# A change to a kernel

A Trainium2 kernel in raw Bass. Each change is traced through the code before it is run; then its result is given, and at the end why.

## The inputs

From the reference program:

~~~python
D_MODEL = 1024
BATCH = 1
SEQ = 512
DEPTH = 1
HGRN_HEADS = 4
HGRN_HEAD_DIM = 128
HGRN_WIDTH = HGRN_HEADS * HGRN_HEAD_DIM
HGRN_CHUNK = 64
FOX_HEADS = 8
FOX_HEAD_DIM = 64
FOX_WIDTH = FOX_HEADS * FOX_HEAD_DIM
FOX_QBLOCK = 128
PEER_HEADS = 8
PEER_DK = 256
PEER_DK_HALF = PEER_DK // 2
N_KEYS = 128
N_EXPERTS = N_KEYS * N_KEYS
PEER_TOPK = 16
PEER_CHUNK = 128
RMS_EPS = 1e-6
_IN_SIZES = (HGRN_WIDTH, HGRN_WIDTH, HGRN_WIDTH, HGRN_WIDTH,
             FOX_WIDTH, FOX_WIDTH, FOX_WIDTH, FOX_HEADS,
             D_MODEL, D_MODEL)
IN_WIDTH = sum(_IN_SIZES)
IN_SPLITS = tuple(int(v) for v in np.cumsum(_IN_SIZES)[:-1])
kernel_name = "hgrn2_fox_gated_peer_block"
_drawn_inputs = setup_inputs
def setup_inputs(seed: int = 0) -> dict:
    key = jax.random.key(seed)
    ks = jax.random.split(key, 16)
    f32 = jnp.float32
    nrm = lambda k, shape, s: jax.random.normal(k, shape, f32) * s
    return {
        "x": nrm(ks[0], (BATCH, SEQ, D_MODEL), 1.0),
        "norm_mix_w": 1.0 + nrm(ks[1], (DEPTH, D_MODEL), 0.02),
        "w_in": nrm(ks[2], (DEPTH, D_MODEL, IN_WIDTH), D_MODEL ** -0.5),
        "hgrn_lb_logits": nrm(ks[3], (DEPTH + 1, HGRN_WIDTH), 0.5),
        "hgrn_norm_w": 1.0 + nrm(ks[4], (DEPTH, HGRN_WIDTH), 0.02),
        "fox_f_bias": 2.0 + nrm(ks[5], (DEPTH, FOX_HEADS), 0.5),
        "w_branch_hgrn": nrm(ks[6], (DEPTH, HGRN_WIDTH, D_MODEL), HGRN_WIDTH ** -0.5),
        "w_branch_fox": nrm(ks[7], (DEPTH, FOX_WIDTH, D_MODEL), FOX_WIDTH ** -0.5),
        "w_out": nrm(ks[8], (DEPTH, D_MODEL, D_MODEL), D_MODEL ** -0.5),
        "norm_ffn_w": 1.0 + nrm(ks[9], (DEPTH, D_MODEL), 0.02),
        "peer_w_q": nrm(ks[10], (DEPTH, D_MODEL, PEER_HEADS * PEER_DK), D_MODEL ** -0.5),
        "peer_sub_keys": nrm(ks[11], (DEPTH, PEER_HEADS, 2, N_KEYS, PEER_DK_HALF), PEER_DK_HALF ** -0.5),
        "peer_u": nrm(ks[12], (DEPTH, N_EXPERTS, D_MODEL), D_MODEL ** -0.5),
        "peer_v": nrm(ks[13], (DEPTH, N_EXPERTS, D_MODEL), 0.5),
        "norm_final_w": 1.0 + nrm(ks[14], (D_MODEL,), 0.02),
    }
def setup_inputs(seed=0):
    import zlib
    import numpy as np
    out = dict(_drawn_inputs(seed))
    spreads = {}
    factors = {'hgrn_norm_w': 3.012, 'norm_final_w': 2.874}
    for name, (base, spread) in spreads.items():
        noise = np.random.default_rng([zlib.crc32(name.encode()), seed]).standard_normal(out[name].shape)
        drawn = base * np.exp(spread * noise) if base else spread * noise
        out[name] = __import__('jax').numpy.asarray(drawn.astype(out[name].dtype))
    for name, factor in factors.items():
        out[name] = (out[name] * factor).astype(out[name].dtype)
    return out
~~~

## The kernel

This version passes the check below. Parts that the changes do not touch are left out, as marked.

~~~python
import concourse.bass as bass
from concourse import mybir
from contextlib import ExitStack
F32 = mybir.dt.float32
F32R = mybir.dt.float32r
BF16 = mybir.dt.bfloat16
U32 = mybir.dt.uint32
ALU = mybir.AluOpType
ACT = mybir.ActivationFunctionType
AX = mybir.AxisListType
P = 128
D = 1024
T = 512
KD = D // P
NT = T // P
# ... lines 16 to 18 left out
PH = 8
NK = 128
NC = NK
TOPK = 16
EPS = 1e-6
W = KD * P
LOWEST = -3.0e38
RAW, SPL, RING = 4, 8, 4
LEAD = 4
# ... lines 28 to 42 left out
WO0 = BR0 + KD
WQ0 = WO0 + KD
NQ = PH * 2
U0 = WQ0 + NQ
V0 = U0 + NC
# ... lines 48 to 50 left out
EV_OFFX, EV_OFFY, EV_DIAG, EV_OUT, EV = 2, 3, 9, 10, 11
# ... lines 52 to 64 left out
TB = 32
QUAD = 4
TS = 3
DT = T - P
S0 = TS * P
# ... lines 70 to 76 stand in the diff
LAST = 2
KEPT = 8
# ... lines 79 to 102 left out
def build(nc, xT, w_in, w_ff, c_head, norm_mix, lb_logits, hgrn_norm, fox_bias, w_a, w_b, w_out, norm_ffn, w_q, keys,
          u_t, u_rows, v_tab, norm_final, c_f32, c_mask, c_iota, y):
# ... lines 105 to 111 stand in the diff
    def sem(name):
        return outer.enter_context(nc.semaphore(name))
    with outer:
        raw = sb(outer, "raw", [P, RAW, W])
# ... lines 116 to 121 left out
        bank = [outer.enter_context(nc.psum_tensor(f"bank{i}", [P, T], F32)) for i in range(6)]
# ... lines 123 to 126 left out
        def spl(n, part, cols):
            s = spl_slot(n)
            return spl_a[:, part, s, cols] if s < RING else spl_b[:, part, s - RING, cols]
# ... lines 130 to 135 stand in the diff
            if n < BR0:
                return w_in[:, COLS[n]:COLS[n] + P].rearrange("(k p) c -> p k c", p=P)
            if n < WO0:
# ... lines 139 to 145 left out
            if n < V0:
                return u_t[n - U0, :, :]
# ... lines 148 to 154 stand in the diff
                dst = raw[:, s, :].rearrange("p (k c) -> p k c", k=KD)
                sp.dma_start(dst[:, 0:4, :], w_a[:, c:c + P].rearrange("(k p) c -> p k c", p=P)) \
# ... lines 157 to 162 left out
            else:
                sp.dma_start(raw[:, s, :], unit_source(n)).then_inc(unit_loaded[s], 16)
# ... lines 165 to 168 left out
        def split_hi(eng, n):
            s = n % RAW
            eng.wait_ge(unit_loaded[s], 16 * loads_before(n, s))
            if spl_before(n) is not None:
                eng.wait_ge(unit_used, last_step(spl_before(n)) + 1)
            eng.activation(spl(n, 0, slice(0, W)), raw[:, s, :], ACT.Copy).then_inc(hi_done, 1)
        def split_lo(eng, n):
            eng.wait_ge(hi_done, n + 1)
            eng.tensor_tensor(spl(n, 1, slice(0, W)), raw[:, n % RAW, :],
                              spl(n, 0, slice(0, W)).bitcast(F32), ALU.subtract).then_inc(lo_done, 1)
# ... lines 179 to 190 left out
        ctx = ExitStack()
        with ctx:
# ... lines 193 to 282 left out
            def gpsimd_mixers(pool):
# ... lines 284 to 287 left out
                pool.wait_ge(lo_done, 2)
# ... lines 289 to 300 left out
                for n in range(N_IN):
                    split_lo(pool, n + LEAD)
                    if n == FF0 + 1:
# ... lines 304 to 307 left out
                        pool.tensor_tensor(ff[:, 1, :], ff[:, 1, :], negc[:, :], ALU.add).then_inc(ff_abs, 1)
# ... lines 309 to 312 left out
                    if n == FF0 + 5:
                        pool.wait_ge(lo_done, n + LEAD + 1)
# ... lines 315 to 366 left out
            def hgrn_exp(act_e, e):
                if e >= EV * HH:
                    return
                h, kind = divmod(e, EV)
# ... lines 371 to 390 left out
            def scalar_mixers(act_e):
# ... lines 392 to 395 left out
                for k in range(KD):
# ... lines 397 to 399 left out
                    if k == 1:
# ... lines 401 to 404 left out
                        act_e.activation(spl(0, 0, half_cols[1]), raw[:, 0, half_cols[1]], ACT.Copy) \
                            .then_inc(hi_done, 1)
# ... lines 407 to 420 left out
                for n in range(N_IN):
                    if n >= EARLY and unit_of_step(n) is not None:
                        split_hi(act_e, unit_of_step(n))
                    p, part = divmod(n - FX_STEP0, 3)
# ... lines 425 to 472 left out
            def vector_mixers(dve):
# ... lines 474 to 478 left out
                for k in range(KD):
# ... lines 480 to 483 left out
                    if k == 1:
                        dve.wait_ge(first_hi, 1)
                        dve.tensor_tensor(spl(0, 1, half_cols[0]), raw[:, 0, half_cols[0]],
                                          spl(0, 0, half_cols[0]).bitcast(F32), ALU.subtract).then_inc(first_lo, 1)
# ... lines 488 to 512 left out
                def pre1(e):
# ... lines 514 to 523 left out
                    dve.tensor_tensor(o[:, :, 0, :], mid, c[:, :, 0, :], ALU.subtract).then_inc(hg_diff, 1)
# ... lines 525 to 549 left out
                def post(e):
                    h, kind = divmod(e, EV)
# ... lines 552 to 583 left out
                for n in range(N_IN):
                    pr = pbank(n)
                    if n - 3 in ON_STEP:
                        h = ON_STEP.index(n - 3)
                        dve.wait_ge(on_mm, h + 1)
                        dve.tensor_scalar(cum[:, h, :], mean_bank(h), 1.0 / P, EPS,
                                          ALU.mult, ALU.add).then_inc(on_mean, 1)
# ... lines 591 to 598 left out
                    if n == N_IN - 1:
                        for k in range(KD):
                            dve.wait_ge(ab_hi, k + 1)
                            dve.tensor_tensor(abs_[:, 1, k, :], ab[:, k, :], abs_[:, 0, k, :].bitcast(F32),
                                              ALU.subtract).then_inc(ab_lo, 1)
# ... lines 604 to 629 left out
                    if HF0 < n <= HQ0:
                        f = n - 1
                        dve.wait_ge(f_sig, f + 1)
                        dve.tensor_scalar(cum[:, f, :], kk[:, f, :], lbt[:, 5, f:f + 1], lbt[:, 4, f:f + 1],
                                          ALU.mult, ALU.add).then_inc(f_ready, 1)
# ... lines 635 to 657 left out
                    if n == FF0 + 5:
                        dve.wait_ge(ff_log, 1)
                        dve.tensor_tensor_scan(negc[:, :], ff[:, 1, :], ff[:, 0, :], 0.0,
                                               ALU.mult, ALU.subtract).then_inc(ff_scan, 1)
# ... lines 662 to 666 left out
                    p, part = divmod(n - FX_STEP0, 3)
# ... lines 668 to 686 left out
            def tensor_mixers(pe):
                def project(n):
                    if n:
                        pe.wait_ge(lo_done, last_step(n) + 1)
# ... lines 691 to 693 left out
                    if HI0 <= n < FF0:
                        i, s0 = n % 4, (n & ~3) % SPL
                        t = slice(i * P, (i + 1) * P)
                        half = spl_a if s0 < RING else spl_b
# ... lines 698 to 701 left out
                    elif n == 0:
                        for k in range(KD):
# ... lines 704 to 706 left out
                            if k == 4:
                                pe.wait_ge(lo_done, 1)
# ... lines 709 to 720 left out
                def hgrn_mm(e):
                    h, kind = divmod(e, EV)
# ... lines 723 to 806 left out
                for n in range(N_IN):
# ... lines 808 to 820 left out
                    p, part = divmod(n - FX_STEP0, 3)
# ... lines 822 to 834 left out
        ctx = ExitStack()
        with ctx:
            abs_ = sb(ctx, "ab_split", [P, 2, KD, T], F32R)
            gate = sb(ctx, "gate", [P, 2, 2, T])
            part = sb(ctx, "part", [P, 2, T])
            mbuf = sb(ctx, "mbuf", [P, 2, T])
            xbuf = sb(ctx, "xbuf", [P, 2, T])
            sqb = sb(ctx, "sqb", [P, 2, T])
            nb = sb(ctx, "nb", [P, 2, T])
# ... lines 844 to 849 stand in the diff
            sg_ready, br_free, m_ready, m_hi, m_lo = (sem("sg_ready"), sem("br_free"), sem("m_ready"),
                                                      sem("m_hi"), sem("m_lo"))
            mchain = sem("mchain")
            h_ready, h_sq, h_sum, h_ms, h_mean, h_root = sem("h_ready"), sem("h_sq"), sem("h_sum"), sem("h_ms"), \
# ... lines 854 to 862 left out
            def sync_queries(sp):
                def gates(c):
# ... lines 865 to 875 left out
                for n in range(BR0, U0):
# ... lines 877 to 884 left out
                    if 0 <= c < KD - 2:
                        sp.wait_ge(h_ready, c + 1)
# ... lines 887 to 890 left out
                store_scores(sp, NQ - 2)
                store_scores(sp, NQ - 1)
# ... lines 893 to 898 stand in the diff
                    act_e.wait_ge(row_done, k + 1 if k < HH else HH)
                    if k >= HH:
                        act_e.wait_ge(fx_out, k - HH + 1)
                    act_e.activation(abs_[:, 0, k, :], ab[:, k, :], ACT.Copy).then_inc(ab_hi, 1)
                for n in range(BR0, U0):
# ... lines 904 to 911 left out
                    elif n < WQ0:
                        c = n - WO0
                        act_e.wait_ge(h_ready, c + 1)
# ... lines 915 to 921 left out
                        act_e.wait_ge(hw_ready, c + 1)
# ... lines 923 to 934 stand in the diff
                    dve.wait_ge(unit_used, BR0 + c + 1)
                    for b in range(2):
                        ins = dve.tensor_tensor(part[:, b, :], bank[2 * ((c + 1) % 2) + b][:, :], gate[:, c % 2, b, :],
# ... lines 938 to 943 left out
                    dve.tensor_tensor(act[:, 1, c, :], mbuf[:, c % 2, :], act[:, 0, c, :].bitcast(F32),
                                      ALU.subtract).then_inc(m_lo, 1)
                for c in range(KD):
                    dve.wait_ge(xres_in[c % 2], 16 * (c // 2 + 1))
                    dve.wait_ge(unit_used, WO0 + c + 1)
                    dve.tensor_tensor(ab[:, c, :], bank[4 + c % 2][:, :], xbuf[:, c % 2, :], ALU.add) \
                        .then_inc(h_ready, 1)
                    dve.wait_ge(h_ready, c + 1)
# ... lines 952 to 962 left out
                    dve.tensor_tensor(abs_[:, 1, c, :], mbuf[:, c % 2, :], abs_[:, 0, c, :].bitcast(F32),
                                      ALU.subtract).then_inc(hw_lo, 1)
                dve.wait_ge(h_ms, 1)
                dve.tensor_scalar(nb[:, 0, :], bank[6][:, :], 1.0 / D, EPS, ALU.mult, ALU.add).then_inc(h_mean, 1)
# ... lines 967 to 976 left out
                for j in range(NQ):
# ... lines 978 to 982 left out
                    if j < KD:
# ... lines 984 to 990 left out
                        dve.tensor_tensor(act[:, 1, j, :], mbuf[:, j % 2, :], act[:, 0, j, :].bitcast(F32),
                                          ALU.subtract).then_inc(x2_lo, 1)
# ... lines 993 to 995 left out
            def tensor_queries(pe):
                for c in range(KD):
                    n = BR0 + c
                    pe.wait_ge(lo_done, n + 1)
# ... lines 1000 to 1011 left out
                for c in range(KD):
                    n = WO0 + c
                    pe.wait_ge(lo_done, n + 1)
                    if c >= 2:
                        pe.wait_ge(h_ready, c - 1)
# ... lines 1017 to 1033 left out
                for j in range(NQ):
                    n = WQ0 + j
                    pe.wait_ge(lo_done, n + 1)
# ... lines 1037 to 1047 left out
                pe.wait_ge(lo_done, U0 + 1)
                pe.wait_ge(x2_lo, KD)
                pe.wait_ge(qt_ready, NQ - 1)
                unit_product(bank[0][:, 0:DT], U0, act, cols=slice(0, DT)).then_inc(unit_used, 1)
# ... lines 1052 to 1075 left out
        gates_in = mixbuf[:, 0:8 * DT].rearrange("p (s b c t) -> p s b c t", s=2, c=4, t=TB)
# ... lines 1077 to 1081 left out
        g_row = sb(outer, "g_row", [P, SLOTS])
        a_row = sb(outer, "a_row", [P, SLOTS])
        v_rows = v_tab.rearrange("a b d -> (a b) d")
        mix_in = [sem("mix_in0"), sem("mix_in1")]
        gelu_stored = [sem(f"gelu_stored{i}") for i in range(4)]
        expert_ready = sem("expert_ready")
        row_in = [sem(f"row_in{i}") for i in range(ROWS)]
        row_used = sem("row_used")
# ... lines 1090 to 1096 stand in the diff
            half, c = part_no % 2, expert_chunk(4 * part_no)
            for s in range(4):
                sp.wait_ge(gelu_stored[s], 16 * (c // 4 + 1))
            sp.dma_start(gelu_in[:, half, :, :], gelu_d[c:c + 4, :, :].rearrange("c p t -> p c t")) \
                .then_inc(mix_in[half], 16)
        def gather(pool, g):
            if g < SLOTS:
                pool.wait_ge(expert_ready, g // (2 * TOPK) + 1)
# ... lines 1105 to 1107 left out
            pool.indirect_dma_start(out=rows[:, g % ROWS, :], out_offset=None,
                                    in_=u_rows[:, :] if g < SLOTS else v_rows,
                                    in_offset=bass.IndirectOffsetOnAxis(ap=expert[:, s:s + 1], axis=0)) \
                .then_inc(row_in[g % ROWS], 16)
        def u_dot(dve, g, x):
            row = rows[:, g % ROWS, :]
# ... lines 1114 to 1116 left out
        ctx = ExitStack()
        with ctx:
# ... lines 1119 to 1124 left out
            top_i = sb(ctx, "top_i", [P, 2, 2, TOPK], U32)
            pair_v = sb(ctx, "pair_v", [P, 2, PH, TOPK])
            pair_i = sb(ctx, "pair_i", [P, 2, TOPK], U32)
# ... lines 1128 to 1135 stand in the diff
            hot_words = hot[:, :, :, :, :].rearrange("p q s t k -> p (q s t k)")
            acc = hot_words[:, 0:2 * D].rearrange("p (h d) -> p h d", h=2)
# ... lines 1138 to 1140 left out
            iota_in = sem("iota_in")
            sc_loaded = [sem(f"sc_loaded{i}") for i in range(PAIRS)]
            heads_read = sem("heads_read")
            z_free = sem("z_free")
# ... lines 1145 to 1150 stand in the diff
            def small(at):
                return bank[3][:, at:at + 4 * TOPK]
            iota = bank[3][:, 0:P]
            rank = small(P).bitcast(U32).rearrange("p (a s k) -> p a s k", a=2, s=2)
            key_f = small(P + 4 * TOPK).rearrange("p (a s k) -> p a s k", a=2, s=2)
            top_v0 = bank[3][:, P + 8 * TOPK:P + 10 * TOPK].rearrange("p (a k) -> p a k", a=2)
            gsum = bank[3][:, P + 10 * TOPK:P + 10 * TOPK + 2 * PH].rearrange("p (s h) -> p s h", s=2)
# ... lines 1158 to 1180 stand in the diff
                sem("row_sum"), sem("f_sq"), sem("f_bias"), sem("f_root"), sem("f_inv"), sem("f_wide"),
                sem("f_out"), sem("stored"))
# ... lines 1183 to 1188 left out
            def _(sp):
                def scores(m):
                    if m >= PAIRS:
                        sp.wait_ge(heads_read, m - PAIRS + 1)
                    sp.dma_start(scb[:, m % PAIRS, :, :, :].rearrange("p h s k -> p (h s) k"),
                                 scores_d[TILES[m // 4], :, 4 * (m % 4):4 * (m % 4) + 4, :]) \
                        .then_inc(sc_loaded[m % PAIRS], 16)
# ... lines 1196 to 1202 stand in the diff
                    for m in range(PAIRS, 16):
# ... lines 1204 to 1211 stand in the diff
                    if U0 + LOAD_LEAD + j < N_UNITS:
                        load_unit(sp, U0 + LOAD_LEAD + j)
                    if j == FINAL_W_AT:
                        sp.wait_ge(tk_slots, NT)
# ... lines 1216 to 1223 left out
                for i in range(TS):
                    for half in range(2):
# ... lines 1226 to 1229 left out
                        sp.dma_start(y[i * P:(i + 1) * P, half * T:(half + 1) * T],
                                     rows[:, i, half * T:(half + 1) * T]).then_inc(stored, 16)
# ... lines 1232 to 1242 stand in the diff
            def _(act_e):
                def weight_hi(j):
                    act_e.wait_ge(a_mult, j + 1)
                    if j >= AWS:
                        act_e.wait_ge(unit_used, V0 + j - AWS + 1)
                    act_e.activation(aws[:, 0, j % AWS, :], aw[:, j % 2, :], ACT.Copy).then_inc(a_hi, 1)
                for j in range(NC):
                    n = U0 + j
                    split_hi(act_e, n + LEAD)
                    act_e.wait_ge(unit_used, n + 1)
# ... lines 1253 to 1259 stand in the diff
                    act_e.activation(z, bank[j % 2][:, 0:DT], ACT.Gelu).then_inc(z_free, 1)
                    for q in range(NQUAD):
                        if QUAD_AT[q] != j:
# ... lines 1263 to 1265 left out
                        if at == 0 and b >= 2:
                            act_e.wait_ge(stage_stored[b % 2], 16 * (b // 2))
# ... lines 1268 to 1270 left out
                        if at == TB - QUAD:
                            act_e.wait_ge(quad_out, q + 1)
                            act_e.dma_start(dense_d[b, :, :], stage[:, b % 2, :, :].rearrange("p c t -> p (c t)")) \
                                .then_inc(stage_stored[b % 2], 16)
# ... lines 1275 to 1290 left out
                    if j == NC - 3:
                        act_e.wait_ge(row_used, SLOTS)
# ... lines 1293 to 1307 left out
                for i in range(TS):
                    for half in range(2):
                        act_e.wait_ge(bank_final, 2 * i + half + 1)
                        act_e.activation(square[:, half, :], out_bank[i][half][:, :], ACT.Square,
                                         accum_out=fin[:, i, half:half + 1]).then_inc(f_sq, 1)
# ... lines 1313 to 1320 left out
            def _(dve):
                count = [0]
                made = [0, 0]
                def mark(ins):
                    count[0] += 1
                    ins.then_inc(tchain, 1)
                def settle(hold=False):
                    dve.wait_ge(tchain, count[0])
                    if hold:
                        dve.nop(nofuse=True)
                def dots(n):
                    for g in range(made[0], made[0] + n):
                        u_dot(dve, g, x_rows[:, :, :].rearrange("p b t -> p (b t)"))
                    made[0] += n
                def quads(n):
                    for q in range(made[1], made[1] + n):
                        if q >= HOTS:
                            dve.wait_ge(quad_done, q - HOTS + 1)
                        cols = slice(q * QUAD, (q + 1) * QUAD)
                        dve.tensor_tensor(hot[:, q % HOTS, :, :, :],
                                          iota.unsqueeze(1).unsqueeze(1).to_broadcast([P, 2, QUAD, NK]),
# ... lines 1342 to 1352 stand in the diff
                    rest = [knock[:, l * n:(l + 1) * n] for l in range(len(lists))]
                    for values, index, src in lists:
# ... lines 1355 to 1373 left out
                def retrieve_pair(i, p):
# ... lines 1375 to 1395 left out
                    settle()
                    mark(dve.tensor_copy(rank_f[:, :, :, :], rank[:, :, :, :]))
# ... lines 1398 to 1404 stand in the diff
                                           .unsqueeze(3).to_broadcast([P, 4, TOPK, TOPK]),
                                           ranks, ALU.is_equal))
# ... lines 1407 to 1424 left out
                                    expert_f[:, :, :].rearrange("p h k -> p (h k)")).then_inc(expert_ready, 1)
                def shift(i):
# ... lines 1427 to 1432 stand in the diff
                    mark(dve.tensor_reduce(gsum[:, 0, :], e, AX.X, ALU.add))
# ... lines 1434 to 1454 stand in the diff
                        dve.wait_ge(a_lo, j - 1)
                    dve.tensor_tensor(aw[:, j % 2, :].rearrange("p (b t) -> p b t", t=TB),
                                      gelu_in[:, half, j % 4, :].rearrange("p (b t) -> p b t", t=TB),
                                      gates_in[:, half, :, j % 4, :], ALU.mult).then_inc(a_mult, 1)
                def weight_lo(j):
                    dve.wait_ge(a_hi, j + 1)
                    dve.tensor_tensor(aws[:, 1, j % AWS, :], aw[:, j % 2, :], aws[:, 0, j % AWS, :].bitcast(F32),
                                      ALU.subtract).then_inc(a_lo, 1)
                def add_row(g):
                    s = g - SLOTS
                    row = rows[:, g % ROWS, :]
                    dve.wait_ge(row_in[g % ROWS], 16 * (g // ROWS + 1))
                    if s == 0:
                        dve.wait_ge(row_h, 1)
                        dve.scalar_tensor_tensor(out=acc[:, 0, :], in0=row, scalar=a_row[:, 0:1], in1=row_bank,
                                                 op0=ALU.mult, op1=ALU.add).then_inc(row_used, 1)
                    elif s == 1:
                        dve.tensor_scalar(acc[:, 1, :], row, a_row[:, 1:2], None, ALU.mult).then_inc(row_used, 1)
# ... lines 1473 to 1477 left out
                for i in range(NT):
                    for p in range(PH // 2):
                        if i and p == 1:
                            slots_out(i - 1)
                        retrieve_pair(i, p)
                        if i == 0:
                            expert_rows(p)
                    shift(i)
                quads(8)
                dots(4)
# ... lines 1488 to 1496 stand in the diff
                weight(1)
                weight_lo(0)
                weight_lo(1)
                dve.wait_ge(z_gelu, 1)
# ... lines 1501 to 1507 stand in the diff
                    for s in range(min(SLOTS, j * SLOTS // ROW_STEPS), min(SLOTS, (j + 1) * SLOTS // ROW_STEPS)):
                        add_row(SLOTS + s)
# ... lines 1510 to 1513 left out
                    if j == NC - 4:
                        dve.wait_ge(row_used, 2 * SLOTS)
                        dve.tensor_tensor(acc[:, 0, :], acc[:, 0, :], acc[:, 1, :], ALU.add).then_inc(row_sum, 1)
                    if j == NC - 3:
                        dve.wait_ge(f_sq, 1)
                        dve.tensor_scalar(fin[:, TS, BIAS:BIAS + 1], fin[:, TS, SUM_SQ0:SUM_SQ0 + 1], 1.0 / D, EPS,
                                          ALU.mult, ALU.add).then_inc(f_bias, 1)
# ... lines 1521 to 1527 left out
                for i in range(TS):
# ... lines 1529 to 1532 left out
                    dve.tensor_scalar(fin[:, i, BIAS:BIAS + 1], fin[:, i, SUM_SQ0:SUM_SQ0 + 1], 1.0 / D, EPS,
                                      ALU.mult, ALU.add).then_inc(f_bias, 1)
# ... lines 1535 to 1542 left out
            def _(pe):
# ... lines 1544 to 1549 left out
                def expert_product(j, i):
                    for half in range(2):
                        d = slice(half * T, (half + 1) * T)
                        t = slice(i * P, (i + 1) * P)
                        ins = passes(out_bank[i][half][:, :], aws[:, 0, j % AWS, t], aws[:, 1, j % AWS, t],
                                     spl(V0 + j, 0, d), spl(V0 + j, 1, d), False, j == NC - 1)
                        if j == NC - 1:
# ... lines 1557 to 1568 stand in the diff
                    for q in range(NQUAD):
                        if QUAD_AT[q] != j:
# ... lines 1571 to 1573 left out
                            pe.wait_ge(quad_out, q - 1)
                        for t in range(QUAD):
# ... lines 1576 to 1582 stand in the diff
                                ins = nc.tensor.transpose(bank[2][:, a * P:(a + 1) * P],
                                                          slot[:, i % 2, a, :, :].rearrange("p h k -> p (h k)"), ident)
                            ins.then_inc(tk_tr, 1)
                pe.wait_ge(quad_out, NQUAD)
                residual(out_bank[0], 0, False)
                residual(out_bank[1], 1, False)
                pe.wait_ge(row_used, SLOTS)
                residual([x_rows[:, 0, :], x_rows[:, 1, :]], TS, True).then_inc(row_h, 1)
                for j in range(NC - LAST):
                    expert_ready_for(j)
                    for i in range(TS):
                        if j == 0 and i == 2:
                            pe.wait_ge(z_free, NC)
# ... lines 1596 to 1603 left out
def kernel(x, norm_mix_w, w_in, hgrn_lb_logits, hgrn_norm_w, fox_f_bias, w_branch_hgrn, w_branch_fox,
# ... lines 1605 to 1626 left out
    arrays = {
# ... lines 1628 to 1642 left out
        "u_rows": c(peer_u[0]),
        "v_tab": c(peer_v[0].reshape(NK, NC, D)),
# ... lines 1645 to 1651 stand in the diff
            for n, a in arrays.items()}
    y = nc.dram_tensor("out_y", (T, D), F32, kind="ExternalOutput").ap()
# ... lines 1654 to 1656 left out
~~~

## The check

Each version is built for the chip and then run in the instruction-level simulator with its race detector on. The run must end, and the outputs must be finite and agree with the reference within bounds. A version can fail by a data race, a semaphore race, a deadlock, NaN or inf, wrong values, a read of memory that it has not written, or a refusal by the build. The simulator fills memory that was never written with NaN and refuses most reads of bytes that still belong to an earlier tile. The race detector takes semaphore waits and drains, with what follows from them, as order. Queue order serves between TensorE's matmuls and transposes, except in the row-tile case below; on another engine it does not order a compute instruction's write after an earlier compute instruction's read, whatever the distance. It also counts as data races, when nothing orders them, two engines on one PSUM bank and 32-partition quadrant, reads included; two matmuls from different row tiles of one tiling mode into one bank and quadrant; and two Pool instructions in which different Q7 cores both read or both write the same 16 partitions, the cores being counted from each operand's start partition. A wait on an engine's compute instruction covers its earlier compute instructions. Most reads of SBUF or PSUM bytes last written under another tensor's name are refused, padding included.

## Change 1, to the kernel above

~~~diff
--- before.py
+++ after.py
@@ -70,7 +70,13 @@
 TILES = [3, 0, 1, 2]
 SLOTS = PH * TOPK
 ROWS = 6
-NQUAD = DT // QUAD
+PLACED = 1
+DB = (DT - P) // TB
+NQUAD = (DT - P) // QUAD
+VEC_PIECE = [66, 68, 70, 73, 75, 78, 80, 83, 87, 90, 93, 95, 98, 100, 102, 105, 108, 111, 114, 116, 118, 120, 122,
+             125, 127, 128, 130, 132, 134, 135]
+VEC_UNIT = [44, 46, 48, 50, 52, 54, 56, 58, 62, 64, 66, 68, 70, 72, 74, 76, 78, 82, 84, 86, 88, 90, 92, 94, 96,
+            102, 104, 106, 108, 110]
 HOTS = 4
 PAIRS = 3
 AWS = 3
@@ -105,7 +111,9 @@
     gates_d = nc.dram_tensor("gates_raw", (16, P, T), F32, kind="Internal").ap()
     scores_d = nc.dram_tensor("key_scores", (NT, P, NQ, NK), F32, kind="Internal").ap()
     gelu_d = nc.dram_tensor("gelu_ux", (NC, P, DT), F32, kind="Internal").ap()
-    dense_d = nc.dram_tensor("dense_gates", (DT // TB, P, NC * TB), F32, kind="Internal").ap()
+    dense_d = nc.dram_tensor("dense_gates", (DB, P, NC * TB), F32, kind="Internal").ap()
+    placed_d = nc.dram_tensor("placed_gates", (P * NC * P, 1), F32, kind="Internal").ap()
+    placed_rows = placed_d.rearrange("(p x) o -> p (x o)", p=P)
     outer = ExitStack()
     def sb(ctx, name, shape, dt=F32):
         return ctx.enter_context(nc.sbuf_tensor(name, shape, dt))
@@ -130,6 +138,12 @@
         unit_loaded = [sem(f"unit_loaded{i}") for i in range(RAW)]
         ab_hi, ab_lo = sem("ab_hi"), sem("ab_lo")
         hi_done, lo_done, unit_used = sem("hi_done"), sem("lo_done"), sem("unit_used")
+        vec_lo, placed_zero = sem("vec_lo"), sem("placed_zero")
+        def wait_lo(eng, n):
+            if n - U0 in VEC_UNIT:
+                eng.wait_ge(vec_lo, VEC_UNIT.index(n - U0) + 1)
+            else:
+                eng.wait_ge(lo_done, n + 1 - sum(m < n - U0 for m in VEC_UNIT))
         def unit_source(n):
             if n == FF0:
                 return w_ff.rearrange("(k p) c -> p k c", p=P)
@@ -148,7 +162,7 @@
             return v_tab[:, expert_chunk(n - V0), :]
         def load_unit(sp, n):
             if n >= RAW:
-                sp.wait_ge(lo_done, n - RAW + 1)
+                wait_lo(sp, n - RAW)
             s = n % RAW
             if BR0 <= n < WO0:
                 c = (n - BR0) * P
@@ -844,6 +858,8 @@
             scs = sb(ctx, "scs", [P, 2, NT, NK])
             key_t = sb(ctx, "key_t", [P, NQ, NK])
             qt = sb(ctx, "qt", [P, 2, T])
+            blank = sb(ctx, "blank", [P, 2 * P])
+            blank_ready = sem("blank_ready")
             keys_in = sem("keys_in")
             gate_in = [sem("gate_in0"), sem("gate_in1")]
             xres_in = [sem("xres_in0"), sem("xres_in1")]
@@ -893,6 +909,9 @@
             def gpsimd_queries(pool):
                 for n in range(BR0, U0):
                     split_lo(pool, n + LEAD)
+                    if n == WO0:
+                        pool.wait_ge(h_ready, 1)
+                        pool.memset(blank[:, :], 0.0).then_inc(blank_ready, 1)
             def scalar_queries(act_e):
                 for k in range(KD):
                     act_e.wait_ge(g_done, k + 1 if k < HH else HH)
@@ -923,12 +942,19 @@
                         act_e.activation(abs_[:, 0, c, :], mbuf[:, c % 2, :], ACT.Copy).then_inc(hw_hi, 1)
                     else:
                         k = n - WQ0
+                        if k < 4:
+                            act_e.wait_ge(blank_ready, 1)
+                            part = placed_rows[:, k * NC * P // 4:(k + 1) * NC * P // 4]
+                            act_e.dma_start(part.rearrange("p (r x) -> p r x", x=2 * P),
+                                            blank[:, :].unsqueeze(1).to_broadcast([P, NC // 8, 2 * P])) \
+                                .then_inc(placed_zero, 16)
                         if k == 0:
                             act_e.wait_ge(h_mean, 1)
                             act_e.activation(nb[:, 1, :], nb[:, 0, :], ACT.Sqrt).then_inc(h_root, 1)
                         if k < KD:
                             act_e.wait_ge(x2_ready, k + 1)
                             act_e.activation(act[:, 0, k, :], mbuf[:, k % 2, :], ACT.Copy).then_inc(x2_hi, 1)
+                act_e.wait_ge(placed_zero, 64)
             def vector_queries(dve):
                 for c in range(KD):
                     dve.wait_ge(sg_ready, c + 1)
@@ -1090,7 +1116,9 @@
         z_gelu, a_ready = sem("z_gelu"), sem("a_ready")
         def mix_gates(sp, part_no):
             half, c = part_no % 2, expert_chunk(4 * part_no)
-            sp.dma_start(gates_in[:, half, :, :, :].rearrange("p b c t -> p b (c t)"),
+            sp.dma_start(gates_in[:, half, 0:4, :, :].rearrange("p b c t -> p (b c t)"),
+                         placed_rows[:, c * P:(c + 4) * P]).then_inc(mix_in[half], 16)
+            sp.dma_start(gates_in[:, half, 4:, :, :].rearrange("p b c t -> p b (c t)"),
                          dense_d[:, :, c * TB:(c + 4) * TB].rearrange("b p x -> p b x")) \
                 .then_inc(mix_in[half], 16)
         def mix_gelu(sp, part_no):
@@ -1128,8 +1156,10 @@
             rank_f = sb(ctx, "rank_f", [P, 2, 2, TOPK])
             slot = sb(ctx, "slot", [P, 2, 3, PH, TOPK])
             expert_f = sb(ctx, "expert_f", [P, 2, TOPK])
-            slot_t = sb(ctx, "slot_t", [P, 3, DT])
-            iota_f = sb(ctx, "iota_f", [P, P])
+            slot_t = sb(ctx, "slot_t", [P, 3, DT - P])
+            place = sb(ctx, "place", [P, SLOTS], U32)
+            place_g = sb(ctx, "place_g", [P, SLOTS])
+            iota_f = sb(ctx, "iota_f", [P, 2, P])
             scb = sb(ctx, "scb", [P, PAIRS, 2, 2, NK])
             aw = scb[:, :, :, :, :].rearrange("p m h s k -> p (m h s k)")[:, 0:2 * DT].rearrange("p (j t) -> p j t", j=2)
             hot = sb(ctx, "hot", [P, HOTS, 2, QUAD, NK])
@@ -1145,6 +1175,7 @@
             tk_shift, tk_exp, tk_slots, tk_tr = sem("tk_shift"), sem("tk_exp"), sem("tk_slots"), sem("tk_tr")
             tchain = sem("tchain")
             hot_ready, hotg_ready = sem("hot_ready"), sem("hotg_ready")
+            placed_in = sem("placed_in")
             quad_done = sem("quad_done")
             quad_out = sem("quad_out")
             stage_stored = [sem("stage_stored0"), sem("stage_stored1")]
@@ -1158,23 +1189,28 @@
             GATES_MIX_AT = [119, 122]
             FINAL_W_AT = 96
             SCORES_AT = [0, 0, 0, 8, 14, 19, 24, 30, 35, 41, 46, 52, 58, 64, 70, 76]
-            EXP_AT = [20, 41, 63, 85]
-            SLOTS_AT = [None, 43, 65, 91]
-            GATHER_AT = [6, 6, 6, 7, 7, 7, 8, 11, 12, 13, 14, 15, 16, 17, 18, 20, 21, 22, 22, 23, 25, 26, 27, 27,
-                         28, 29, 30, 31, 32, 33, 33, 34, 35, 36, 37, 38, 39, 39, 40, 41, 42, 43, 44, 45, 46, 47,
-                         49, 50, 51, 52, 54, 55, 56, 57, 59, 60, 61, 63, 64, 65, 66, 68, 69, 71, 72, 73, 75, 76,
-                         77, 79, 80, 81, 83, 84, 90, 90, 91, 91, 92, 92, 93, 94, 94, 95, 95, 96, 96, 97, 97, 98,
-                         98, 99, 99, 100, 100, 101, 101, 102, 102, 103, 103, 104, 104, 105, 105, 106, 106, 107,
-                         107, 108, 108, 109, 109, 110, 110, 111, 111, 112, 112, 113, 113, 114, 114, 115, 115, 116,
-                         116, 117]
-            PAIR_DOTS = [0, 2, 4, 4, 6, 6, 6, 6, 6, 4, 4, 4, 4, 4, 4, 4]
-            PAIR_QUADS = [0, 0, 0, 0, 0, 0, 0, 0, 0, 8, 8, 8, 8, 8, 8, 8]
+            EXP_AT = [18, 39, 66, 94]
+            SLOTS_AT = [None, None, 68, 99]
+            GATHER_AT = [3, 3, 3, 4, 4, 4, 5, 8, 9, 10, 11, 12, 13, 14, 15, 17, 18, 19, 20, 21, 22, 23, 24, 24, 25,
+                         26, 27, 28, 29, 29, 30, 31, 32, 33, 34, 35, 35, 36, 37, 38, 40, 41, 42, 43, 45, 46, 47,
+                         48, 49, 50, 51, 52, 54, 54, 55, 56, 57, 59, 60, 61, 61, 63, 64, 65, 66, 67, 68, 69, 71,
+                         72, 74, 75, 77, 79, 81, 82, 84, 86, 88, 90, 92, 94, 98, 98, 99, 99, 100, 100, 101, 101,
+                         102, 102, 103, 103, 104, 104, 105, 105, 106, 106, 107, 107, 108, 108, 109, 109, 110, 110,
+                         111, 111, 112, 112, 113, 113, 114, 114, 115, 115, 116, 116, 117, 117, 118, 118, 119, 119,
+                         120, 120]
+            PUT_AT = [41, 42, 42, 42, 43, 44, 44, 44, 44, 45, 46, 46, 46, 47, 48, 48, 49, 50, 50, 50, 51, 52, 52,
+                      52, 53, 53, 54, 54, 55, 57, 58, 58, 59, 60, 60, 60, 62, 62, 62, 62, 63, 64, 64, 64, 65, 66,
+                      66, 66, 67, 68, 68, 68, 69, 70, 70, 70, 70, 71, 72, 72, 72, 73, 73, 74, 75, 76, 77, 78, 78,
+                      78, 78, 78, 79, 80, 80, 80, 80, 81, 82, 82, 83, 83, 84, 84, 84, 84, 85, 86, 86, 86, 86, 86,
+                      87, 87, 88, 88, 89, 89, 90, 90, 90, 90, 91, 92, 92, 92, 92, 92, 94, 98, 98, 98, 100, 100,
+                      100, 102, 102, 102, 104, 104, 104, 106, 106, 118, 118, 118, 118, 118]
+            PAIR_DOTS = [0, 2, 4, 4, 6, 6, 6, 6, 6, 6, 6, 6, 6, 4, 4, 4]
+            PAIR_QUADS = [0, 0, 0, 0, 0, 0, 0, 0, 0, 0, 0, 0, 0, 8, 12, 12]
             PIECES = 8
-            QUAD_AT = [49, 50, 50, 51, 52, 52, 53, 54, 54, 55, 56, 56, 57, 57, 58, 59, 59, 60, 61, 61, 62, 62, 63,
-                       64, 65, 65, 66, 67, 67, 68, 69, 69, 70, 71, 71, 72, 72, 73, 74, 75, 75, 76, 77, 77, 78, 78,
-                       79, 80, 80, 81, 82, 83, 83, 84, 85, 86, 86, 87, 88, 89, 89, 90, 91, 91, 94, 94, 95, 95, 96,
-                       96, 97, 97, 99, 99, 100, 100, 101, 102, 102, 103, 104, 104, 105, 105, 107, 107, 108, 108,
-                       109, 109, 110, 110, 112, 112, 113, 113]
+            QUAD_AT = [74, 76, 76, 77, 78, 78, 80, 80, 81, 82, 82, 83, 84, 84, 85, 85, 86, 87, 88, 88, 89, 90, 90,
+                       91, 91, 92, 92, 93, 93, 94, 95, 95, 96, 96, 97, 97, 98, 98, 99, 99, 101, 102, 103, 103, 104,
+                       104, 105, 105, 106, 106, 107, 107, 109, 109, 110, 111, 111, 112, 112, 113, 114, 114, 115,
+                       115]
             a_mult, a_hi, a_lo = sem("a_mult"), sem("a_hi"), sem("a_lo")
             bank_final, row_h, final_in = sem("bank_final"), sem("row_h"), sem("final_in")
             row_sum, f_sq, f_bias, f_root, f_inv, f_wide, f_out, stored = (
@@ -1196,7 +1232,7 @@
                 for s in range(2):
                     sp.wait_ge(sc_stored[s], 16 * (NQ // 2))
                 scores(0)
-                sp.dma_start(iota_f[:, :], c_iota).then_inc(iota_in, 16)
+                sp.dma_start(iota_f[:, :, :].rearrange("p a k -> p (a k)"), c_iota).then_inc(iota_in, 16)
                 for m in range(1, PAIRS):
                     scores(m)
                 for j in range(2 * NC):
@@ -1204,8 +1240,9 @@
                         if SCORES_AT[m] == j:
                             scores(m)
                     if j == GATES_MIX_AT[0]:
+                        sp.wait_ge(placed_in, 16 * SLOTS)
                         for half in range(2):
-                            sp.wait_ge(stage_stored[half], 16 * (DT // TB // 2))
+                            sp.wait_ge(stage_stored[half], 16 * (DB // 2))
                     for part_no in range(2):
                         if GATES_MIX_AT[part_no] == j:
                             mix_gates(sp, part_no)
@@ -1232,11 +1269,25 @@
                 sp.wait_ge(stored, 16 * (2 * TS + 1))
             @block.gpsimd
             def _(pool):
+                def put(k):
+                    if k == 0:
+                        pool.wait_ge(tk_slots, PLACED + 1)
+                        pool.wait_ge(placed_zero, 64)
+                    elif k % TOPK == 0:
+                        pool.wait_ge(placed_in, 16 * k)
+                    pool.indirect_dma_start(out=placed_d[:, :],
+                                            out_offset=bass.IndirectOffsetOnAxis(ap=place[:, k:k + 1], axis=0),
+                                            in_=place_g[:, k:k + 1], in_offset=None, compute_op=ALU.add) \
+                        .then_inc(placed_in, 16)
                 for j in range(NC):
-                    split_lo(pool, U0 + LEAD + j)
+                    if LEAD + j not in VEC_UNIT:
+                        split_lo(pool, U0 + LEAD + j)
                     for g in range(len(GATHER_AT)):
                         if GATHER_AT[g] == j:
                             gather(pool, g)
+                    for k in range(SLOTS):
+                        if PUT_AT[k] == j:
+                            put(k)
                 for g in range(len(GATHER_AT), 2 * SLOTS):
                     gather(pool, g)
             @block.scalar
@@ -1253,7 +1304,7 @@
                     kept = j >= NC - KEPT
                     if j == NC - KEPT:
                         for half in range(2):
-                            act_e.wait_ge(stage_stored[half], 16 * (DT // TB // 2))
+                            act_e.wait_ge(stage_stored[half], 16 * (DB // 2))
                     if j >= 4 and not kept:
                         act_e.wait_ge(gelu_stored[j % 4], 16 * (j // 4))
                     z = gelu_in[:, j // 4 % 2, j % 4, :] if kept else gl[:, j % 4, :]
@@ -1342,11 +1393,18 @@
                                           slot_t[:, 0:2, cols].unsqueeze(3).to_broadcast([P, 2, QUAD, NK]),
                                           ALU.is_equal).then_inc(hot_ready, 1)
                     made[1] += n
+                def low_part(piece):
+                    if piece in VEC_PIECE:
+                        n = U0 + VEC_UNIT[VEC_PIECE.index(piece)]
+                        dve.wait_ge(hi_done, n + 1)
+                        dve.tensor_tensor(spl(n, 1, slice(0, W)), raw[:, n % RAW, :],
+                                          spl(n, 0, slice(0, W)).bitcast(F32), ALU.subtract).then_inc(vec_lo, 1)
                 def fill(m, x):
                     def share(n):
                         return n * (x + 1) // PIECES - n * x // PIECES
                     if m % 4 == 0 and m and x == 2:
                         normalise(m // 4 - 1)
+                    low_part(PIECES * m + x)
                     quads(share(PAIR_QUADS[m]))
                     dots(share(PAIR_DOTS[m]))
                 def top16(lists, n, m, x):
@@ -1398,7 +1456,7 @@
                     settle()
                     if m == 0:
                         dve.wait_ge(iota_in, 16)
-                        mark(dve.tensor_copy(iota, iota_f[:, :]))
+                        mark(dve.tensor_copy(iota, iota_f[:, 0, :]))
                         settle()
                     mark(dve.tensor_tensor(pick[:, :, :, :],
                                            rank_f[:, :, :, :].rearrange("p a s k -> p (a s) k")
@@ -1427,6 +1485,25 @@
                     dve.tensor_tensor(slot[:, i % 2, 2, :, :], pair_v[:, i % 2, :, :],
                                       pair_v[:, i % 2, :, 0:1].to_broadcast([P, PH, TOPK]), ALU.subtract) \
                         .then_inc(tk_shift, 1)
+                def place_index():
+                    row = slot[:, PLACED % 2, 0, :, :].rearrange("p h k -> p (h k)")
+                    chunk = slot[:, PLACED % 2, 1, :, :].rearrange("p h k -> p (h k)")
+                    mark(dve.tensor_copy(place[:, :], chunk))
+                    settle()
+                    mark(dve.tensor_scalar(place[:, :], place[:, :], 3, None, ALU.bitwise_and))
+                    settle()
+                    mark(dve.tensor_copy(place_g[:, :], place[:, :]))
+                    mark(dve.scalar_tensor_tensor(out=row, in0=row, scalar=float(NC * P), in1=iota_f[:, 1, :],
+                                                  op0=ALU.mult, op1=ALU.add))
+                    settle()
+                    mark(dve.scalar_tensor_tensor(out=row, in0=chunk, scalar=float(P), in1=row,
+                                                  op0=ALU.mult, op1=ALU.add))
+                    settle()
+                    mark(dve.scalar_tensor_tensor(out=row, in0=place_g[:, :], scalar=float(TB - P), in1=row,
+                                                  op0=ALU.mult, op1=ALU.add))
+                    settle()
+                    mark(dve.tensor_copy(place[:, :], row))
+                    settle()
                 def normalise(i):
                     e = slot[:, i % 2, 2, :, :]
                     dve.wait_ge(tk_exp, i + 1)
@@ -1434,21 +1511,24 @@
                     settle()
                     mark(dve.reciprocal(gsum[:, 1, :], gsum[:, 0, :]))
                     settle()
-                    gates = e if i else g_row[:, :].rearrange("p (h k) -> p h k", h=PH)
+                    if i == PLACED:
+                        place_index()
+                    flat = {0: g_row, PLACED: place_g}
+                    gates = flat[i][:, :].rearrange("p (h k) -> p h k", h=PH) if i in flat else e
                     dve.tensor_tensor(gates, e, gsum[:, 1, :].unsqueeze(2).to_broadcast([P, PH, TOPK]), ALU.mult) \
                         .then_inc(tk_slots, 1)
                 def slots_out(i):
-                    if i == 0:
+                    if i <= PLACED:
                         return
-                    dve.wait_ge(tk_tr, i)
-                    cols = slice(TILES[i] * P, (TILES[i] + 1) * P)
+                    dve.wait_ge(tk_tr, i - PLACED)
+                    cols = slice((i - PLACED - 1) * P, (i - PLACED) * P)
                     mark(dve.tensor_copy(slot_t[:, :, cols],
                                          bank[2][:, 0:3 * P].rearrange("p (a t) -> p a t", a=3)))
                     settle()
                 def weight(j):
                     half = j // 4 % 2
                     if j % 4 == 0:
-                        dve.wait_ge(mix_in[half], 16 + 32 * (j // 8))
+                        dve.wait_ge(mix_in[half], 32 + 48 * (j // 8))
                     if j < KEPT:
                         dve.wait_ge(z_free, NC - KEPT + j + 1)
                     if j >= 2:
@@ -1488,9 +1568,10 @@
                 normalise(NT - 1)
                 dots(2)
                 slots_out(NT - 1)
-                for step in range(16):
+                for step in range(12):
+                    low_part(PIECES * NT * PH // 2 + step)
                     quads(2)
-                    dots(2 + step % 2)
+                    dots(min(2 + step % 2, SLOTS - made[0]))
                 dots(SLOTS - made[0])
                 assert made == [SLOTS, NQUAD], made
                 weight(0)
@@ -1501,7 +1582,7 @@
                 dve.tensor_tensor(a_row[:, :], a_row[:, :], g_row[:, :], ALU.mult) \
                     .then_inc(a_ready, 1)
                 dve.wait_ge(a_ready, 1)
-                dve.wait_ge(lo_done, V0 + LEAD)
+                wait_lo(dve, V0 + LEAD - 1)
                 for j in range(NC):
                     if j + 2 < NC:
                         weight(j + 2)
@@ -1557,12 +1638,12 @@
                             ins.then_inc(bank_final, 1)
                     return ins
                 def expert_ready_for(j):
-                    pe.wait_ge(lo_done, V0 + j + 1)
+                    wait_lo(pe, V0 + j)
                     pe.wait_ge(a_lo, j + 1)
                 for j in range(NC):
                     n = U0 + j
                     if j >= 1:
-                        pe.wait_ge(lo_done, n + 1)
+                        wait_lo(pe, n)
                         if j >= 2:
                             pe.wait_ge(z_free, j - 1)
                         unit_product(bank[j % 2][:, 0:DT], n, act, cols=slice(0, DT)).then_inc(unit_used, 1)
@@ -1576,7 +1657,7 @@
                             ins = nc.tensor.matmul(bank[4 + q % 2][:, t * P:(t + 1) * P], hot[:, q % HOTS, 0, t, :],
                                                    hot[:, q % HOTS, 1, t, :], start=True, stop=True)
                         ins.then_inc(quad_done, 1)
-                    for i in range(1, NT):
+                    for i in range(PLACED + 1, NT):
                         if SLOTS_AT[i] == j:
                             pe.wait_ge(tk_slots, i + 1)
                             for a in range(3):
@@ -1645,7 +1726,9 @@
         "norm_final": c(np.broadcast_to(norm_final_w, (P, D))),
         "c_f32": c_f32.astype(np.float32),
         "c_mask": c(np.stack(masks, axis=1).reshape(P, 8 * P).astype(np.float32)),
-        "c_iota": c(np.broadcast_to(np.arange(P, dtype=np.float32), (P, P))),
+        "c_iota": c(np.concatenate([np.broadcast_to(np.arange(P, dtype=np.float32), (P, P)),
+                                    np.broadcast_to((t[0] // TB * P + t[0] % TB).astype(np.float32)[:, None], (P, P))],
+                                   axis=1)),
     }
     nc = bacc.Bacc("TRN2", target_bir_lowering=False, num_devices=1)
     args = {n: nc.dram_tensor("in_" + n, a.shape, mybir.dt.from_np(a.dtype), kind="ExternalInput").ap()
~~~

### Trace

1. Hunks in order.
- Constants: `PLACED = 1`, `DB = 8`, `NQUAD = 64` (was 96), `VEC_PIECE` and `VEC_UNIT`.
- DRAM: `dense_d` shrinks to DB blocks; `placed_d` and its view `placed_rows` are new.
- Semaphores `vec_lo`, `placed_zero`; helper `wait_lo`; `load_unit` waits through it.
- `blank` [P, 256] and `blank_ready`: Pool memsets it, ACT sends four zeroing DMAs and waits for 64.
- `mix_gates` reads blocks 0:4 from `placed_rows` and the rest from `dense_d`.
- `slot_t` shrinks to [P, 3, 256]; `place`, `place_g` and a two-part `iota_f` are added, with `placed_in`.
- Schedules: `EXP_AT`, `SLOTS_AT`, `GATHER_AT`, `PUT_AT`, `PAIR_DOTS`, `PAIR_QUADS`, `QUAD_AT`.
- Sync: the iota load and the waits before mixing. Pool: `put`, and skipping of `VEC_UNIT`. ACT: the stage wait.
- DVE: `low_part`, `place_index`, `normalise`, `slots_out`, the wait in `weight`, a closing loop of 12 steps. PE: `wait_lo`, transposes from tile 2. Host: `c_iota`.

2. Low-part counting. DT = 512 - 128 = 384. `VEC_PIECE` and `VEC_UNIT` have 30 entries each. Unit 43 waits for `lo_done` U0+44. Unit 45 waits for U0+46-1, because Pool skipped 44. Units from V0 subtract 30. Pool's last low part is V0+3, and `wait_lo(dve, V0 + LEAD - 1)` asks for V0+4-30, exactly the total of `lo_done` after it. For `vec_lo`, unit 44 gives 1 and unit 110 gives 30. The DVE low part waits for `hi_done` n+1, and that ACT write itself waited on `unit_used` for the spl slot, so the overwrite is ordered.

3. Do all thirty pieces run? `fill` numbers them 8m+x, so 0 to 127; the closing loop gives 128 to 139. The last entry is 135. The lines of `top16` that call `fill` are left out, but the old totals were 56 + 8 + 32 = 96 quads against an asserted 96, which needs every share of `PAIR_QUADS` to be made. All thirty run.

4. Zeroing. Each part is 4096 columns, r = 16, x = 256, and the broadcast is NC // 8 = 16 by 256. Shapes agree. The memset waits for `h_ready` 1, which follows PE's first out product; the DMAs wait for `blank_ready`; ACT waits for the full 64 before leaving. The local name `part` hides the tensor `part` in `scalar_queries`; no printed ACT line there uses that tensor, and some lines are left out.

5. Placed index. `mix_gates` flattens (b c t) over 4 by 4 by 32, so an element of chunk c sits at row*16384 + (c - c%4)*128 + b*128 + (c%4)*32 + t. The code forms row*16384 + (b*128 + t) + c*128 + (c%4)*(32-128), the same number. The maximum is below 2^21, exact in fp32. For c = 5, b = 1, t = 3 and row 0 both give 512+128+32+3 = 675.

6. Can the accumulating scatters lose an addend? The Trainium skill's page on DMA says duplicate indices within one DMA keep one writer, and that nothing holds the bytes between an accumulate's read and write. Within one put the 128 tokens differ in (b, t). Within one head the sixteen experts of a token are distinct pairs. Between heads, `pool.wait_ge(placed_in, 16 * k)` waits for the full total. At k = 0 Pool waits for `tk_slots` 2 and `placed_zero` 64. Addresses never overlap unordered.

7. `place_index` on DVE: each dependent pair is split by `settle()`. The copy to `place_g` and the first scalar_tensor_tensor touch different bytes. The gates then overwrite `place_g` after the last settle. `mix_in` rises 32 for gates plus 16 for gelu per round, and `weight` waits for 32 + 48*(j // 8), the same gates-first order as before. Sync waits for `placed_in` 2048 before mixing.

8. Quad totals. `PAIR_QUADS` is thirteen zeros, then 8, 12, 12: sum 32. The unchanged `quads(8)` after the pair loop brings 40. Twelve steps of `quads(2)` bring 64, so the assertion holds. Dots: 76 + 4 + 2 = 82, steps add 30 to make 112, and the rest is 16.

9. Which columns of `slot_t` does each quad read, and are they written? `slots_out(0)` and `slots_out(1)` return at once. `slots_out(2)` runs at i = 3, p = 1, before pair m = 13, and writes `slice((i - PLACED - 1) * P, (i - PLACED) * P)` = 0:128. `slots_out(3)` writes 128:256. Quad q reads columns 4q to 4q+3. The pair loop makes quads 0 to 31 (columns 0 to 127), all written in m = 13 to 15.

10. After the loop the order on DVE is `shift(3)`, `quads(8)`, `dots(4)`, `normalise(NT - 1)`, `dots(2)`, `slots_out(NT - 1)`. The `quads(8)` makes q = 32 to 39, reading `slot_t[:, 0:2, 128:160]`. Does any earlier line write those bytes? The only writer on view is `slots_out`, and for these columns only its call with i = 3, three calls later. It even needs `tk_tr` 2, which needs `tk_slots` 4 from `normalise(3)`, so it cannot come sooner. Before the change, quads 56 to 63 stood here, on columns 224 to 255 of the second of three tiles, already copied. With one tile fewer, 32 quads are the most that have data, and 40 are made.

11. Could something stop the run before quad 32? It waits for `quad_done` 29, the product of quad 28 at PE step 93. Quad 39 waits for 36, the product of quad 35 at step 97. `QUAD_AT` has exactly 40 entries up to 99, and the transposes for tile 3 follow at 99. `vec_lo` units through 96 are made by piece 127, and unit 102 is not needed by PE until step 102. ACT's exp at 94 loads unit 98, whose slot needs unit 94, piece 125. No cycle appears, so quad 32 is reached.

12. Is the missing order a race instead? The read of quads 32 to 39 and the later write in `slots_out(3)` are both on DVE, with settles in `normalise` between, so they are ordered, in the wrong direction. `slot_t` is a new tensor of this scope: columns 128:160 hold the NaN fill or bytes last written under another name. Either is an unwritten read. is_equal would turn NaN into zeros and lose gates, but the read itself comes first.

13. Weighing: the index arithmetic, scatter ordering and split counts hold on the printed lines. The read of `slot_t` columns 128 to 159 before their only write happens on every schedule. The forecast is a refused read of never-written memory at quad 32.

Verdict before the run: it reads memory that it has not written, or goes out of bounds (chance of passing: 4 in 100).

### Result

The version read memory that it had not written, or went out of bounds.

~~~text
RuntimeError: Attempt to read data for sbuf tensor slot_t (id: 61) accessed memory that's potentially conflicting with
  - xbuf (line 119, 
~~~

## Trying a fix

Step 10 found it: the refused tensor `slot_t` matches `quads(8)` reading columns 128 to 159 before `slots_out(3)`; the message is cut after `xbuf (line 119,`. Those quads must follow the copy, and their `QUAD_AT` entries, 96 to 99, must follow tile 3's transposes at 99.

~~~diff
--- before.py
+++ after.py
@@ -1209,7 +1209,7 @@
             PIECES = 8
             QUAD_AT = [74, 76, 76, 77, 78, 78, 80, 80, 81, 82, 82, 83, 84, 84, 85, 85, 86, 87, 88, 88, 89, 90, 90,
-                       91, 91, 92, 92, 93, 93, 94, 95, 95, 96, 96, 97, 97, 98, 98, 99, 99, 101, 102, 103, 103, 104,
-                       104, 105, 105, 106, 106, 107, 107, 109, 109, 110, 111, 111, 112, 112, 113, 114, 114, 115,
-                       115]
+                       91, 91, 92, 92, 93, 93, 94, 95, 95, 103, 103, 104, 104, 105, 105, 106, 106, 107, 107, 108,
+                       108, 109, 109, 110, 110, 111, 111, 112, 112, 113, 113, 114, 114, 115, 115, 116, 116, 117,
+                       117, 118, 118]
             a_mult, a_hi, a_lo = sem("a_mult"), sem("a_hi"), sem("a_lo")
             bank_final, row_h, final_in = sem("bank_final"), sem("row_h"), sem("final_in")
@@ -1564,13 +1564,12 @@
                             expert_rows(p)
                     shift(i)
-                quads(8)
                 dots(4)
                 normalise(NT - 1)
                 dots(2)
                 slots_out(NT - 1)
-                for step in range(12):
+                for step in range(16):
                     low_part(PIECES * NT * PH // 2 + step)
                     quads(2)
-                    dots(min(2 + step % 2, SLOTS - made[0]))
+                    dots(2)
                 dots(SLOTS - made[0])
                 assert made == [SLOTS, NQUAD], made
~~~

Quads 0 to 31 read the first tile, and sixteen steps make quads 32 to 63 after its successor is copied, totalling 64. Dots total 82 + 32 + 14 = 128. Two dots per step keep gathers ahead; quads at 103 to 118 follow the transposes and precede ACT step 120. Low part 110 still precedes PE step 110. A wait among left-out ACT lines, or a scatter fault hidden so far, remains the main risk. Chance of passing: 69 in 100.

The patched version passed the check.

The pass confirms that quads 32 to 63, made after `slots_out(NT - 1)`, read written columns and that the new schedule ends; the patched version was not run on a chip. The patch cures the fault and gives up making eight quads ahead of the last `normalise`. The `QUAD_AT` times and `dots(2)` were not tested alone. With `quads(8)` removed, twelve steps of two or three quads could also make 32; that was not run.

## Why change 1 failed

The check's rule decides the case: most reads of SBUF or PSUM bytes last written under another tensor's name are refused, and this one was. Before the change, 56 + 8 = 64 quads reached column 255, and two of three tiles were already copied by then. By the code, a chip would be harmed too: stale values would be compared with `iota`, giving wrong one-hots and wrong gates for 32 tokens (not run).

The trace in hindsight. Step 10 decided it, with steps 8 and 9 supplying the counts. One slip in step 10: it puts the write "three calls later", but after `quads(8)` come `dots(4)`, `normalise(NT - 1)` and `dots(2)`, so `slots_out(NT - 1)` is the fourth call after it. Step 12 left open NaN fill or another tensor's bytes; the message points to the latter, so "never-written memory" in step 13 is inexact: the bytes belonged to `xbuf` before, and only `slot_t` had not written them. Step 3 rested partly on left-out `top16` lines, inferring from the old total of 96 that every `fill` is called. The first run reached the `slot_t` read, which fits step 11's finding of no cycle before quad 32. Step 11 has one slip of wording: at step 94 ACT splits unit 98 with `split_hi`, and `load_unit` on the sync engine loads it; the dependence on unit 94 is as stated. With the patched version no second fault showed.

To carry over. When a change removes a tile from a staged buffer and retunes the counts of its consumer, add up the consumer's running total at every call, changed or not, and compare its last column with what the copies before that call have written; a final total that matches its assertion says nothing about this.
